# A change to a kernel

A Trainium2 kernel in raw Bass. Each change is traced through the code before it is run; then its result is given, and at the end why.

## The inputs

From the reference program:

~~~python
D_MODEL = 1024
BATCH = 1
SEQ = 256
DEPTH = 2
BLOCK = 128
EPS = 1e-6
ROPE_BASE = 10000.0
MLA_HEADS = 8
MLA_NOPE = 64
MLA_ROPE = 32
MLA_V = 64
MLA_Q_RANK = 384
MLA_KV_RANK = 256
RET_HEADS = 8
RET_DK = 64
RET_DV = 128
SWA_HEADS = 16
SWA_KV_HEADS = 2
SWA_DIM = 64
WINDOW = 128
SB_HEADS = 8
SB_DIM = 64
D_FF = 3584
N_EXPERTS = 8
TOP_K = 2
MOE_BLOCK = 256
AB_SPLITS = (MLA_Q_RANK, MLA_KV_RANK, MLA_ROPE, RET_HEADS * RET_DK, RET_HEADS * RET_DK, RET_HEADS * RET_DV, RET_HEADS * RET_DV)
AB_IN = sum(AB_SPLITS)
AB_MIX = MLA_HEADS * MLA_V + RET_HEADS * RET_DV
CD_SPLITS = (SWA_HEADS * SWA_DIM, SWA_KV_HEADS * SWA_DIM, SWA_KV_HEADS * SWA_DIM, SB_HEADS * SB_DIM, SB_HEADS * SB_DIM, SB_HEADS * SB_DIM)
CD_IN = sum(CD_SPLITS)
CD_MIX = SWA_HEADS * SWA_DIM + SB_HEADS * SB_DIM
kernel_name = "hybrid_mla_retention_swa_stickbreak_moe"
_drawn_inputs = setup_inputs
def setup_inputs(seed: int = 0) -> dict:
    key = jax.random.key(seed)
    ks = iter(jax.random.split(key, 32))
    NE = (DEPTH + 1) // 2
    NO = DEPTH // 2
    def w(shape, fan_in):
        return jax.random.normal(next(ks), shape, jnp.float32) * (fan_in ** -0.5)
    def gain(shape):
        return 1.0 + 0.02 * jax.random.normal(next(ks), shape, jnp.float32)
    return {
        'x': jax.random.normal(next(ks), (BATCH, SEQ, D_MODEL), jnp.float32),
        'ab_norm': gain((NE, D_MODEL)),
        'ab_w_in': w((NE, D_MODEL, AB_IN), D_MODEL),
        'mla_q_norm': gain((NE, MLA_Q_RANK)),
        'mla_w_uq': w((NE, MLA_Q_RANK, MLA_HEADS * (MLA_NOPE + MLA_ROPE)), MLA_Q_RANK),
        'mla_kv_norm': gain((NE, MLA_KV_RANK)),
        'mla_w_ukv': w((NE, MLA_KV_RANK, MLA_HEADS * (MLA_NOPE + MLA_V)), MLA_KV_RANK),
        'ret_gn': gain((NE, RET_HEADS * RET_DV)),
        'ab_w_out': w((NE, AB_MIX, D_MODEL), AB_MIX),
        'ffn_norm': gain((NE, D_MODEL)),
        'ffn_w_gate': w((NE, D_MODEL, D_FF), D_MODEL),
        'ffn_w_up': w((NE, D_MODEL, D_FF), D_MODEL),
        'ffn_w_down': w((NE, D_FF, D_MODEL), D_FF),
        'cd_norm': gain((NO, D_MODEL)),
        'cd_w_in': w((NO, D_MODEL, CD_IN), D_MODEL),
        'swa_sinks': 0.5 * jax.random.normal(next(ks), (NO, SWA_HEADS), jnp.float32),
        'cd_w_out': w((NO, CD_MIX, D_MODEL), CD_MIX),
        'moe_norm': gain((NO, D_MODEL)),
        'moe_router': w((NO, D_MODEL, N_EXPERTS), D_MODEL),
        'moe_w_gate': w((NO, N_EXPERTS, D_MODEL, D_FF), D_MODEL),
        'moe_w_up': w((NO, N_EXPERTS, D_MODEL, D_FF), D_MODEL),
        'moe_w_down': w((NO, N_EXPERTS, D_FF, D_MODEL), D_FF),
        'final_norm': gain((D_MODEL,)),
    }
def setup_inputs(seed=0):
    import zlib
    import numpy as np
    out = dict(_drawn_inputs(seed))
    spreads = {}
    factors = {'mla_q_norm': 8.0,
     'mla_kv_norm': 3.275,
     'ret_gn': 3.955,
     'cd_norm': 3.147,
     'swa_sinks': 26.665,
     'final_norm': 7.989,
     'ffn_norm': 3.0,
     'moe_norm': 4.513}
    for name, (base, spread) in spreads.items():
        noise = np.random.default_rng([zlib.crc32(name.encode()), seed]).standard_normal(out[name].shape)
        drawn = base * np.exp(spread * noise) if base else spread * noise
        out[name] = __import__('jax').numpy.asarray(drawn.astype(out[name].dtype))
    for name, factor in factors.items():
        out[name] = (out[name] * factor).astype(out[name].dtype)
    return out
~~~

## The kernel

This version passes the check below. Parts that the changes do not touch are left out, as marked.

~~~python
from contextlib import ExitStack
import concourse.bass as bass
from concourse import mybir
F32 = mybir.dt.float32
F32R = mybir.dt.float32r
I32 = mybir.dt.int32
ALU = mybir.AluOpType
ACT = mybir.ActivationFunctionType
AX = mybir.AxisListType.X
P = 128
TB = 2
D = 1024
# ... lines 13 to 15 left out
Q_RANK, KV_RANK, ROPE = 384, 256, 32
RET_H, RET_DK, RET_DV = 8, 64, 128
AB_IN = 3744
A_KV, A_KR, A_RQK, A_RV, A_RG = 384, 640, 672, 1696, 2720
# ... lines 20 to 31 left out
IN_CH = 8
UNIT = 1024
NBUF = 4
SLOT = 2048
SLOT_BYTES = SLOT * 4
U_AB_IN = 0
U_AB_OUT = U_AB_IN + 4 * IN_CH
U_FFN = U_AB_OUT + KM
U_CD_IN = U_FFN + 12 * NFC
U_CD_OUT = U_CD_IN + 4 * IN_CH
# ... lines 42 to 58 left out
def trunk(nc, x, consts, decay_t, ab_w_in, w_uq, w_ukv, ab_w_out, f_gate, f_up, f_down,
          cd_w_in, cd_w_out, router, m_gate, m_up, m_down, moe_gain, final_gain, out):
    with ExitStack() as ctx:
# ... lines 62 to 68 left out
        ARENA = CONST_OFF + (CONST_BYTES + 63) // 64 * 64 + 1024
# ... lines 70 to 77 left out
        w_hi = place("w_hi", [P, NBUF, UNIT], F32R, at=SPLIT_AT)
        w_lo = place("w_lo", [P, NBUF, UNIT], F32R, at=SPLIT_AT + 16384)
# ... lines 80 to 88 left out
        rT = place("rT", [P, 8, 256], at=ARENA + 16384)
        proj = place("proj", [P, TB, AB_IN], at=ARENA + 24576)
        mix = place("mix", [P, TB, MIX], at=ARENA + 54528)
        latT = place("latT", [P, 5, 256], at=ARENA + 66816)
        rope_t = place("rope_t", [P, 1024], at=ARENA + 71936)
        gn_t = place("gn_t", [P, 256], at=ARENA + 76032)
        assert ARENA + 77056 <= 229344 - base
        decay = place("decay", [P, RET_H, 256], at=XT_AT)
# ... lines 97 to 113 left out
        mix1 = place("mix1", [P, TB, MIX], at=ARENA + 54528)
        sb_buf = [[place(f"sb_{n}{i}", [P, 384], at=SPLIT_AT + 1536 * (3 * j + i)) for i in range(3)]
                  for j, n in enumerate(("abs", "sp", "t", "a"))]
        xe_hi = place("xe_hi", [P, KD, CAP], F32R, at=XT_AT)
        xe_lo = place("xe_lo", [P, KD, CAP], F32R, at=XT_AT + 8192)
        eh = [place(f"eh{i}", [P, FC], at=ARENA + 2048 * i) for i in range(2)]
        hT_hi = place("hT_hi", [P, 4, CAP], F32R, at=ARENA + 4096)
        hT_lo = place("hT_lo", [P, 4, CAP], F32R, at=ARENA + 6144)
        g_moe_row = place("g_moe_row", [P, D], at=XT_AT + 12288)
        y_hi = place("y_hi", [P, D], F32R, at=ARENA + 8192)
        y_lo = place("y_lo", [P, D], F32R, at=XT_AT + 4096)
        gate_sums = place("gate_sums", [P, 256], at=CONST_OFF + 4 * CONST_AT["cos_m"] // 32 * 32 + 32)
        pick = place("pick", [P, TB, CAP], at=ARENA + 12288)
        pick_g = place("pick_g", [P, TB, CAP], at=ARENA + 13312)
        pickT = place("pickT", [P, TB, P], F32R, at=ARENA + 14336)
        rt = place("rt", [P, 1024], at=ARENA + 15360)
        cnt_i = place("cnt_i", [P, 2], I32, at=ARENA + 19456)
        fgain = place("fgain", [P, D], at=CONST_OFF + 4 * CONST_AT["causal"])
        router_sb = place("router_sb", [P, KD, NE], at=SMALL + 768)
        ss, rms, rstd = small[:, 0:2], small[:, 2:4], small[:, 4:6]
        ss4, rs4, ri4 = small[:, 8:12], small[:, 12:16], small[:, 16:20]
        mx, nm, sm = small[:, 20:52], small[:, 52:84], small[:, 84:116]
        snk, rsm = small[:, 116:148], small[:, 148:180]
        pb = [ctx.enter_context(nc.psum_tensor(f"bank{i}", [P, 512], F32))[:, :] for i in range(8)]
        def sem(name):
            return ctx.enter_context(nc.semaphore(name))
        slot_full = [sem(f"slot_full{s}") for s in range(MOE_SLOTS)]
        hi_ready, split_ready, unit_used = (sem(n) for n in ("hi_ready", "split_ready", "unit_used"))
        dve_step, act_step = sem("dve_step"), sem("act_step")
        tables_in = sem("tables_in")
        consts_in, x_in, decay_in, router_in, gain_in, g_moe_in, rows_scaled, out_done = (
            sem(n) for n in ("consts_in", "x_in", "decay_in", "router_in", "gain_in", "g_moe_in", "rows_scaled",
                             "out_done"))
        sq_done, rms_done, rstd_done, xn_done, xT_banked, xT_hi_done, xT_done, h_done = (
            sem(n) for n in ("sq_done", "rms_done", "rstd_done", "xn_done", "xT_banked", "xT_hi_done",
                             "xT_done", "h_done"))
# ... lines 150 to 158 stand in the diff
            sem(n) for n in ("s_banked", "nm_done", "exp_done", "pT_banked", "pT_done", "pv_done"))
        mla_out = sem("mla_out")
        ret_banked, ret_decayed, ret_out, gn_var, gn_sd, gn_out = (
            sem(n) for n in ("ret_banked", "ret_decayed", "ret_out", "gn_var", "gn_sd", "gn_out"))
        f_silu, f_prod, f_hi_done, f_lo_done = (
            sem(n) for n in ("f_silu", "f_prod", "f_hi_done", "f_lo_done"))
        kdup_done, cT_banked, cT_act, cT_dve, sink_in, sink_exp, swa_out = (
            sem(n) for n in ("kdup_done", "cT_banked", "cT_act", "cT_dve", "sink_in", "sink_exp", "swa_out"))
        z_banked, ln_done, sp_done, acc_banked, t_done, a_done, sb_pv = (
            sem(n) for n in ("z_banked", "ln_done", "sp_done", "acc_banked", "t_done", "a_done",
                             "sb_pv"))
        sb_out = sem("sb_out")
        logits_banked, shifted, exp_logits, sel_done, pos_banked, count_done, moe_done = (
            sem(n) for n in ("logits_banked", "shifted", "exp_logits", "sel_done", "pos_banked", "count_done",
                             "moe_done"))
        pick_done, y_hi_done, pickT_done = (sem(n) for n in ("pick_done", "y_hi_done", "pickT_done"))
        prep_done, gather_banked, gather_hi, gathered, pgt_banked, pgt_done, e_silu, e_prod, h_banked, \
            hT_done, hT_lo_done, y_done, sc_banked, sc_done = (
                sem("e_" + n) for n in ("prep", "gather_banked", "gather_hi", "gathered", "pgt_banked",
                                        "pgt_done", "silu", "prod", "h_banked", "hT", "hT_lo", "y",
                                        "sc_banked", "sc_done"))
        posm = rt[:, 0:16].rearrange("p (e t) -> p e t", t=TB)
        gate = rt[:, 16:32].rearrange("p (e t) -> p e t", t=TB)
        place_gate = rt[:, 440:441]
        class Steps:
            def __init__(self, sem, eng=None):
                self.sem, self.n, self.eng = sem, 0, eng
            def __call__(self, ins):
                self.n += 1
                ins.then_inc(self.sem, 1)
            def settle(self):
                self.eng.wait_ge(self.sem, self.n)
        vs, as_ = Steps(dve_step), Steps(act_step)
        def f32(ap):
            return ap.bitcast(F32)
        def bc(ap, n, at=1):
# ... lines 195 to 197 left out
        def mm3(out_, a_hi, a_lo, b_hi, b_lo, first, last, **kw):
            nc.tensor.matmul(out_, a_hi, b_hi, start=first, stop=False, **kw)
            nc.tensor.matmul(out_, a_hi, b_lo, start=False, stop=False, **kw)
            return nc.tensor.matmul(out_, a_lo, b_hi, start=False, stop=last, **kw)
        def hi_unit(act, src, buf, width, full, unit):
            act.wait_ge(*full)
            act.wait_ge(unit_used, unit + 1)
            nc.scalar.activation(w_hi[:, buf, 0:width], src, ACT.Copy).then_inc(hi_ready, 1)
# ... lines 206 to 209 left out
        class InProj:
            def __init__(self, layer, w, cols, dst, unit0, loads0):
                self.layer, self.cols, self.dst, self.unit0 = layer, cols, dst, unit0
                self.width = cols // IN_CH
# ... lines 214 to 223 left out
            def evac(self, act, i, jj):
                act.wait_ge(unit_used, self.unit0 + 8 * i + 4 * jj + 4 + NBUF)
                for tb in range(TB):
                    ins = nc.scalar.activation(
                        self.dst[:, tb, bass.ds(i * (2 * self.width) + jj * self.width, self.width)],
                        pb[2 * jj + tb][:, 0:self.width], ACT.Copy, scale=rstd[:, tb:tb + 1])
                ins.then_inc(proj_done, 1)
            def act(self, act):
# ... lines 232 to 234 left out
                with act.Fori(0, IN_CH // 2 - 1) as i:
# ... lines 236 to 239 left out
                n = IN_CH // 2 - 1
# ... lines 241 to 248 left out
            def dve(self, dve):
# ... lines 250 to 252 left out
                with dve.Fori(1, IN_CH // 2) as i:
                    for jj in range(2):
                        self.lo(dve, i, jj)
            def pe(self, pe):
                w = self.width
                with pe.Fori(0, IN_CH // 2) as i:
                    for jj in range(2):
                        pe.wait_ge(proj_done, IN_CH * self.layer + 2 * i + jj + 1)
                        for u in range(4):
# ... lines 262 to 271 left out
                            ins.then_inc(unit_used, 1)
# ... lines 273 to 277 left out
            def loads_rest(self, sp):
                with sp.Fori(1, IN_CH // 2) as i:
# ... lines 280 to 283 left out
        ab = InProj(0, ab_w_in, AB_IN, proj, U_AB_IN, 0)
        cd = InProj(1, cd_w_in, CD_IN, proj1, U_CD_IN, 12)
        def sums_of_squares(act, use, by_block):
# ... lines 287 to 292 left out
            nc.scalar.activation(rms, ss, ACT.Sqrt, bias=const("eps", 0, 1), scale=1.0 / D).then_inc(rms_done, 1)
        def inverse_rms(dve, use):
            dve.wait_ge(rms_done, use + 1)
            nc.vector.reciprocal(rstd, rms).then_inc(rstd_done, 1)
        def turned_act(act, use, gain, dst):
            for k in range(KD):
                act.wait_ge(xT_banked, 4 * use + k // 2 + 1)
                nc.scalar.activation(dst[:, k, :], norm_bank(use, k), ACT.Copy,
                                     scale=const(gain, k, k + 1)).then_inc(xT_hi_done, 1)
        def turned_dve(dve, use, gain):
            for k in range(KD):
                dve.wait_ge(xT_hi_done, KD * use + (k // 2) * 2 + 2)
                nc.vector.scalar_tensor_tensor(
                    out=xT_lo[:, k, :], in0=norm_bank(use, k), scalar=const(gain, k, k + 1),
                    in1=f32(xT_hi[:, k, :]), op0=ALU.mult, op1=ALU.subtract).then_inc(xT_done, 1)
# ... lines 308 to 325 left out
        def mix_pe(pe, layer, src):
# ... lines 327 to 339 left out
            unit0 = U_CD_OUT if layer else U_AB_OUT
            for k in range(KM):
                pe.wait_ge(mixT_done, KM * layer + k + 1)
                pe.wait_ge(split_ready, unit0 + k + 1)
                for tb in range(TB):
                    for n in range(2):
                        t = slice(tb * P, tb * P + P)
                        w = slice(n * 512, n * 512 + 512)
                        ins = mm3(pb[2 * tb + n], mixT_hi[:, k, t], mixT_lo[:, k, t],
                                  w_hi[:, k % NBUF, w], w_lo[:, k % NBUF, w], k == 0, k == KM - 1)
                ins.then_inc(unit_used, 1)
# ... lines 351 to 356 left out
        def mix_act(act, layer, gain):
            def out_hi(k):
                s, before = OUT_SLOTS[layer][k // 2], OUT_BEFORE[layer][k // 2]
                hi_unit(act, out_src(layer, k), k % NBUF, UNIT, (slot_full[s], 16 * (before + 1)),
                        (U_CD_OUT if layer else U_AB_OUT) + k)
            out_hi(0)
            out_hi(1)
            for b in range(6):
                act.wait_ge(mixT_banked, 6 * layer + b + 1)
                for k in (2 * b, 2 * b + 1):
                    nc.scalar.activation(mixT_hi[:, k, :], pb[MIX_BANKS[b]][:, (k % 2) * 256:(k % 2) * 256 + 256],
                                         ACT.Copy, scale=const(gain, k, k + 1)).then_inc(mixT_hi_done, 1)
# ... lines 369 to 371 left out
        def mix_dve(dve, layer, gain, before_sums):
            unit0 = U_CD_OUT if layer else U_AB_OUT
            def out_lo(k):
                lo_unit(dve, out_src(layer, k), k % NBUF, UNIT, unit0 + k)
            out_lo(0)
            out_lo(1)
            for b in range(6):
                dve.wait_ge(mixT_hi_done, KM * layer + 2 * b + 2)
                for k in (2 * b, 2 * b + 1):
                    nc.vector.scalar_tensor_tensor(
                        out=mixT_lo[:, k, :], in0=pb[MIX_BANKS[b]][:, (k % 2) * 256:(k % 2) * 256 + 256],
                        scalar=const(gain, k, k + 1), in1=f32(mixT_hi[:, k, :]), op0=ALU.mult,
# ... lines 384 to 388 left out
            dve.wait_ge(unit_used, unit0 + KM + NBUF)
# ... lines 390 to 395 left out
        class Softmax:
            def __init__(self, heads, first, q, k, v, bias, coef, sinks, turn_banks, out_at):
                self.turn_banks = turn_banks
                self.heads, self.first, self.q, self.k, self.v = heads, first, q, k, v
# ... lines 400 to 424 left out
            def pe_step(self, pe, i):
                if i < self.heads:
                    self.scores(pe, i)
                if 1 <= i <= self.heads:
                    self.turn(pe, i - 1)
                if 2 <= i < self.heads + 2:
                    self.values(pe, i - 2)
            def dve_step(self, dve, i):
                if i < self.heads:
                    self.maximum(dve, i)
                if 1 <= i <= self.heads and self.turned_by_dve(i - 1):
                    self.turned_ready(dve, i - 1)
                    nc.vector.tensor_copy(pT_sb[(i - 1) % 2], self.turned_bank(i - 1)).then_inc(pT_done, 1)
            def maximum(self, dve, i):
# ... lines 439 to 442 left out
                vs(nc.vector.scalar_tensor_tensor(out=s_sb[i % 2], in0=self.bias, scalar=self.coef(i),
                                                  in1=pb[i % 2][:, 0:384], op0=ALU.mult, op1=ALU.add))
                vs.settle()
                vs(nc.vector.tensor_reduce(mx[:, 2 * i:2 * i + 1], s_sb[i % 2][:, 0:P], AX, ALU.max))
                vs(nc.vector.tensor_reduce(mx[:, 2 * i + 1:2 * i + 2], s_sb[i % 2][:, P:384], AX, ALU.max))
                vs.settle()
                m = mx[:, 2 * i:2 * i + 2]
                if self.sinks is None:
                    ins = nc.vector.tensor_scalar(nm[:, 2 * i:2 * i + 2], m, -1.0, None, ALU.mult)
                else:
                    ins = nc.vector.tensor_scalar(nm[:, 2 * i:2 * i + 2], m, self.sinks[:, i:i + 1], -1.0,
                                                  ALU.max, ALU.mult)
                ins.then_inc(nm_done, 1)
            def act_step(self, act, i):
                if i < self.heads:
# ... lines 458 to 465 left out
                if 1 <= i <= self.heads and not self.turned_by_dve(i - 1):
                    self.turned_ready(act, i - 1)
                    nc.scalar.activation(pT_sb[(i - 1) % 2], self.turned_bank(i - 1), ACT.Copy).then_inc(pT_done, 1)
            def turned_by_dve(self, i):
                return self is swa and i % 4 in DVE_TURNS
            def turned_bank(self, i):
                return pb[self.turn_banks[i % len(self.turn_banks)]][:, 0:384]
            def turned_ready(self, eng, i):
                n = self.first + i
                eng.wait_ge(pT_banked, n + 1)
                if n >= 2:
                    eng.wait_ge(pv_done, n - 1)
        def quad_at(bank, i):
            return tuple(bank[:, tb * 256 + (i % 4) * 64:tb * 256 + (i % 4) * 64 + 64] for tb in range(TB))
        DVE_TURNS = (0, 2)
        def half_rows(i):
            return slice((i % 2) * 64, (i % 2) * 64 + 64)
        QK_BANKS = (2, 7)
        MLA_BANKS = (7, 3)
        mla = Softmax(MLA_H, 0, lambda i: qT[0:MLA_D, i, :], lambda i: kT[0:MLA_D, i, :],
                      lambda i, t: kvh[:, t, i * 128 + NOPE:i * 128 + 128], const("causal"), lambda i: 1.0, None, (2,),
                      lambda i: quad_at(pb[MLA_BANKS[i // 4]], i))
        swa = Softmax(SWA_H, MLA_H, lambda i: cT[half_rows(i), i // 2, :],
                      lambda i: cT[half_rows(i), 8 + i // 8, :],
                      lambda i, t: proj1[:, t, C_SV + (i // 8) * 64:C_SV + (i // 8) * 64 + 64], const("dist"),
                      lambda i: -2.0 ** (-8.0 * (i + 1) / SWA_H), const("sinks"), (2,),
                      lambda i: quad_at(pb[3 + i // 4 % 2], i))
        def l0_act(act):
            act.wait_ge(proj_done, IN_CH + 2)
            for tb in range(TB):
                as_(nc.scalar.activation(mix[:, tb, 0:Q_RANK], proj[:, tb, 0:Q_RANK], ACT.Square,
                                         accum_out=ss4[:, tb:tb + 1]))
                as_(nc.scalar.activation(mix[:, tb, Q_RANK:A_KR], proj[:, tb, A_KV:A_KR], ACT.Square,
                                         accum_out=ss4[:, 2 + tb:3 + tb]))
            as_.settle()
            nc.scalar.activation(rs4[:, 0:2], ss4[:, 0:2], ACT.Sqrt, bias=const("eps", 0, 1),
                                 scale=1.0 / Q_RANK).then_inc(lat_rms, 1)
            nc.scalar.activation(rs4[:, 2:4], ss4[:, 2:4], ACT.Sqrt, bias=const("eps", 0, 1),
                                 scale=1.0 / KV_RANK).then_inc(lat_rms, 1)
            for tb in range(TB):
# ... lines 506 to 527 stand in the diff
                    kcat[:, tb, :].rearrange("p (h d) -> p h d", d=MLA_D)[:, :, 0:NOPE],
                    kvh[:, tb, :].rearrange("p (h d) -> p h d", d=128)[:, :, 0:NOPE], ACT.Copy)
            ins.then_inc(nope_done, 1)
            for dst, banked, done, scale in ((qT, q_banked, qT_done, MLA_D ** -0.5), (kT, k_banked, kT_done, 1.0)):
                for part in range(2):
                    act.wait_ge(banked, part + 1)
                    for b in range(2):
                        i = 4 * part + 2 * b
                        ins = nc.scalar.activation(dst[0:MLA_D, i:i + 2, :].rearrange("p h t -> p (h t)"),
                                                   pb[QK_BANKS[b]][0:MLA_D, :], ACT.Copy, scale=scale)
                    ins.then_inc(done, 1)
            for i in range(MLA_H + 1):
                mla.act_step(act, i)
                if i == 3:
                    act.wait_ge(gn_var, 1)
                    nc.scalar.activation(gn_t[:, 128:144],
                                         gn_t[:, 96:128].rearrange("p (g s) -> p g s", s=2)[:, :, 1], ACT.Sqrt,
                                         bias=const("eps", 0, 1)).then_inc(gn_sd, 1)
        def rope(x_, cos, sin, half, a, b, out_, heads=None):
            vs(nc.vector.tensor_tensor(a, x_, cos, ALU.mult))
            vs(nc.vector.tensor_tensor(b[:, :, 0:half], x_[:, :, half:2 * half], sin[:, :, 0:half], ALU.mult))
            vs(nc.vector.tensor_tensor(b[:, :, half:2 * half], x_[:, :, 0:half], sin[:, :, half:2 * half],
                                       ALU.mult))
            vs.settle()
            if heads is not None:
# ... lines 553 to 572 stand in the diff
                           bc(const("cos_r", 64 * tb, 64 * tb + 64), 16), bc(const("sin_r", 64 * tb, 64 * tb + 64), 16),
                           32, rqk[:, tb, :].rearrange("p (h d) -> p h d", d=64),
                           rope_t.rearrange("p (h d) -> p h d", d=64),
                           rqk[:, tb, :].rearrange("p (h d) -> p h d", d=64))
                ins.then_inc(rqk_done, 1)
                dve.wait_ge(rqk_done, tb + 1)
            rot_r(0)
            rot_r(1)
            for tb in range(TB):
                ins = rope(proj[:, tb, A_KR:A_RQK].unsqueeze(1), bc(const("cos_m", 32 * tb, 32 * tb + 32), 1),
                           bc(const("sin_m", 32 * tb, 32 * tb + 32), 1), 16, t3[:, 2 * tb:2 * tb + 1, :],
                           t3[:, 2 * tb + 1:2 * tb + 2, :],
                           kcat[:, tb, :].rearrange("p (h d) -> p h d", d=MLA_D)[:, :, NOPE:MLA_D], heads=MLA_H)
                ins.then_inc(kcat_done, 1)
                dve.wait_ge(kcat_done, tb + 1)
            dve.wait_ge(qh_done, 1)
            for tb in range(TB):
                xq = qh[:, tb, :].rearrange("p (h d) -> p h d", d=MLA_D)[:, :, NOPE:MLA_D]
                ins = rope(xq, bc(const("cos_m", 32 * tb, 32 * tb + 32), 8),
# ... lines 592 to 604 stand in the diff
                if i >= 2:
                    dve.wait_ge(ret_out, i - 1)
                nc.vector.tensor_tensor(s_sb[i % 2][:, 0:256], pb[i % 2][:, 0:256], decay[:, i, :],
                                        ALU.mult).then_inc(ret_decayed, 1)
                nc.vector.tensor_tensor(s_sb[i % 2][:, 256:384], pb[i % 2][:, 256:384], decay[:, i, 0:P],
# ... lines 610 to 624 stand in the diff
                    vs(nc.vector.reciprocal(gn_t[:, 144:160], gn_t[:, 128:144]))
                    vs.settle()
                for g in range(g0, g0 + 4):
                    tb, i = groups[g]
                    nc.vector.tensor_scalar(mix[:, tb, 512 + i * P:512 + i * P + P], ret_o(g),
                                            gn_t[:, 96 + 2 * g:97 + 2 * g], gn_t[:, 144 + g:145 + g],
                                            ALU.subtract, ALU.mult).then_inc(gn_out, 1)
            def gated(tb):
                dve.wait_ge(gn_out, RET_H * (tb + 1))
                dve.wait_ge(silu_rg, TB)
                ins = nc.vector.tensor_tensor(mix[:, tb, 512:MIX], mix[:, tb, 512:MIX], proj[:, tb, A_RG:AB_IN],
                                              ALU.mult)
                vs(ins)
            def mla_quad(m):
                dve.wait_ge(pv_done, 4 * m + 4)
                vs(nc.vector.reciprocal(rsm[:, 8 * m:8 * m + 8], sm[:, 8 * m:8 * m + 8]))
                vs.settle()
                r2 = rsm[:, 8 * m:8 * m + 8].rearrange("p (h t) -> p h t", t=TB)
                for tb in range(TB):
                    ins = nc.vector.tensor_tensor(
                        mix[:, tb, 256 * m:256 * m + 256].rearrange("p (h d) -> p h d", d=64),
# ... lines 646 to 669 stand in the diff
                    for k in range(3):
                        ins = nc.tensor.matmul(pb[3 + 2 * nh + tb][:, 0:384], latT[:, k, tb * P:tb * P + P],
                                               ring[4 + nh][:, k * 384:k * 384 + 384], start=k == 0, stop=k == 2)
            ins.then_inc(qkv_banked, 1)
            pe.wait_ge(slot_full[6], 16)
            for nh in range(2):
                for tb in range(TB):
                    for k in range(2):
                        ins = nc.tensor.matmul(pb[(7, 0, 1, 2)[2 * nh + tb]], latT[:, 3 + k, tb * P:tb * P + P],
                                               ring[6][:, k * 1024 + nh * 512:k * 1024 + nh * 512 + 512],
                                               start=k == 0, stop=k == 1)
            ins.then_inc(qkv_banked, 1)
            pe.wait_ge(qh_done, 1)
            pe.wait_ge(rqk_done, 2)
            for b in range(8):
                for tb in range(TB):
# ... lines 686 to 692 stand in the diff
                for i in range(4 * part, 4 * part + 4):
                    for tb in range(TB):
                        c0 = (i % 2) * 256 + tb * P
                        ins = nc.tensor.transpose(pb[QK_BANKS[i % 4 // 2]][0:MLA_D, c0:c0 + P],
                                                  src[:, tb, i * MLA_D:i * MLA_D + MLA_D], const("ident"))
                ins.then_inc(banked, 1)
            def ret_values(i):
                pe.wait_ge(ret_decayed, 2 * i + 2)
                o0, o1 = (pb[3 + 2 * tb + i // 4][:, (i % 4) * P:(i % 4) * P + P] for tb in range(TB))
                v0, v1 = (proj[:, tb, A_RV + i * P:A_RV + i * P + P] for tb in range(TB))
                a = s_sb[i % 2]
                nc.tensor.matmul(o0, a[:, 0:P], v0, start=True, stop=True)
                nc.tensor.matmul(o1, a[:, P:256], v0, start=True, stop=False)
                nc.tensor.matmul(o1, a[:, 256:384], v1, start=False, stop=True).then_inc(ret_out, 1)
            for i in range(RET_H + 1):
                if i < RET_H:
                    if i >= 2:
                        pe.wait_ge(ret_decayed, 2 * i - 2)
                    r = half_rows(i)
                    nc.tensor.matmul(pb[i % 2][:, 0:256], rT[r, 4 + i // 2, 0:P], rT[r, i // 2, :],
                                     start=True, stop=True)
                    nc.tensor.matmul(pb[i % 2][:, 256:384], rT[r, 4 + i // 2, P:256], rT[r, i // 2, P:256],
                                     start=True, stop=True).then_inc(ret_banked, 1)
                if i >= 1:
                    ret_values(i - 1)
                if i == 1:
                    pe.wait_ge(qrope_done, 2)
                    turn_heads(qh, 0, q_banked)
                if i == 3:
                    pe.wait_ge(qT_done, 1)
                    turn_heads(qh, 1, q_banked)
                if i == 5:
                    pe.wait_ge(qT_done, 2)
                    pe.wait_ge(nope_done, 1)
                    pe.wait_ge(kcat_done, 2)
                    turn_heads(kcat, 0, k_banked)
# ... lines 729 to 738 left out
        def l1_act(act):
            for r in range(0, 9, 2):
                act.wait_ge(cT_banked, r + 1)
                nc.scalar.activation(cT[:, 2 * r:2 * r + 2, :].rearrange("p b t -> p (b t)"), pb[r % 8], ACT.Copy,
                                     scale=0.125 if r in (0, 2, 6) else 1.0).then_inc(cT_act, 1)
            def ln_part(i):
# ... lines 745 to 749 left out
                as_.settle()
                as_(nc.scalar.activation(b, b, ACT.Exp, scale=-1.0))
                as_.settle()
# ... lines 753 to 758 left out
            def quad_out(bank, m, col, done):
                nc.scalar.activation(mix1[:, :, col + 256 * m:col + 256 * m + 256],
                                     bank.rearrange("p (b c) -> p b c", b=TB), ACT.Copy).then_inc(done, 1)
# ... lines 762 to 778 left out
        def l1_dve(dve):
            dve.wait_ge(proj_done, 2 * IN_CH + 2)
# ... lines 781 to 784 left out
            for r in range(1, 9, 2):
# ... lines 786 to 789 left out
                else:
                    ins = nc.vector.tensor_scalar(o, pb[r], 0.125, None, ALU.mult)
                ins.then_inc(cT_dve, 1)
            def softplus(i):
# ... lines 794 to 799 left out
                vs.settle()
                v = sp_.rearrange("p (b q) -> p b q", q=P)[:, 0:3:2, :]
                nc.vector.tensor_tensor(v, v, bc(const("before"), 2), ALU.mult).then_inc(sp_done, 1)
# ... lines 803 to 823 left out
            vs.settle()
            vs(nc.vector.reciprocal(rsm[:, 0:n2], sm[:, 0:n2]))
            dve.wait_ge(swa_out, 4)
            vs.settle()
            r2 = rsm[:, 0:n2].rearrange("p (h t) -> p h t", t=TB)
            for tb in range(TB):
                o = mix1[:, tb, 0:SWA_H * HD].rearrange("p (h d) -> p h d", d=HD)
                ins = nc.vector.tensor_tensor(o, o, bc(r2[:, :, tb], HD, 2), ALU.mult)
            ins.then_inc(mix_done, 1)
        def l1_pe(pe):
            pe.wait_ge(proj_done, 2 * IN_CH + 2)
# ... lines 835 to 915 left out
        def f_gate_up(pe, kind, c, first):
            b0 = 0 if kind == "g" else 2
            for u in range(4):
# ... lines 919 to 928 left out
                ins.then_inc(unit_used, 1)
        G_LAST = U_FFN + 8 + 12 * (NFC - 2)
        def f_down_pe(pe, first, start, stop, fT_hi=fT_hi, fT_lo=fT_lo):
            for t in range(4):
# ... lines 933 to 938 left out
                ins.then_inc(unit_used, 1)
        def f_silu_act(act, c, g_end):
            act.wait_ge(unit_used, g_end + NBUF)
# ... lines 942 to 945 left out
        def f_round(act, c):
            act.wait_ge(f_prod, 2 * c + 2)
            nc.scalar.activation(fT_last_hi if isinstance(c, int) and c == NFC - 1 else fT_hi, fg, ACT.Copy).then_inc(f_hi_done, 1)
        def f_prod_dve(dve, c, u_end):
            dve.wait_ge(unit_used, u_end + NBUF)
            for b in range(2):
                dve.wait_ge(f_silu, 2 * c + b + 1)
                v = fg[:, 2 * b:2 * b + 2, :].rearrange("p j t -> p (j t)")
                nc.vector.tensor_tensor(v, v, pb[2 + b], ALU.mult).then_inc(f_prod, 1)
# ... lines 955 to 975 left out
        def ffn_dve(dve):
# ... lines 977 to 994 left out
            dve.wait_ge(unit_used, U_CD_IN + NBUF)
# ... lines 996 to 1026 left out
        def m_used(kind, c, q):
            return unit_used, UPE * q + (U_MOE + 4 * items.index((kind, c)) + 4 + NBUF)
# ... lines 1029 to 1058 left out
        def m_units(item):
            n0 = 4 * items.index(item)
            return [(n // 2, n % 2, n, n % NBUF) for n in range(n0, n0 + 4)]
# ... lines 1062 to 1067 left out
        def gather_act(act, r, q):
            act.wait_ge(gather_banked, 2 * q + (r + 1))
            nc.scalar.activation(xe_hi[:, 4 * r:4 * r + 4, :].rearrange("p k t -> p (k t)"), pb[2 + r],
                                 ACT.Copy).then_inc(gather_hi, 1)
# ... lines 1072 to 1089 left out
        def prepare_gates(dve, e, part):
            for tb in range(TB):
                nc.vector.tensor_scalar(pick_g[:, tb, :], const("iota", CAP * part, CAP * part + CAP),
                                        posm[:, one(e), tb], gate[:, one(e), tb], ALU.is_equal,
                                        ALU.mult).then_inc(prep_done, 1)
        LAST = NFC - 1
        def moe_act(act, part):
# ... lines 1097 to 1100 left out
            def turned(c, q):
                act.wait_ge(h_banked, 7 * q + (c + 2))
                nc.scalar.activation(hT_hi.rearrange("p j t -> p (j t)"), pb[6], ACT.Copy).then_inc(hT_done, 1)
            def outputs(q):
# ... lines 1105 to 1107 left out
                for n in range(2):
                    nc.scalar.activation(y_hi[:, n * 512:n * 512 + 512], pb[4 + n], ACT.Copy,
                                         scale=place_gate).then_inc(y_hi_done, 1)
            def expert(e, q, last):
                for c in range(1, NFC):
# ... lines 1113 to 1115 left out
                    if c == 1:
                        act.wait_ge(pgt_banked, q + 1)
                        nc.scalar.activation(gate_sums, pb[7][:, 0:256], ACT.Copy,
# ... lines 1119 to 1124 left out
                if last:
# ... lines 1126 to 1144 left out
        def moe_dve(dve, part):
            def product(c, q):
                dve.wait_ge(*m_used("u", c, q))
                dve.wait_ge(e_silu, 7 * q + (c + 1))
                nc.vector.tensor_tensor(eh[c % 2], eh[c % 2], pb[2 * (c % 2) + 1], ALU.mult).then_inc(e_prod, 1)
# ... lines 1150 to 1154 left out
            def outputs_rest(q):
                for n in range(2):
                    w = slice(n * 512, n * 512 + 512)
                    dve.wait_ge(y_hi_done, 2 * q + (n + 1))
                    ins = nc.vector.scalar_tensor_tensor(out=y_lo[:, w], in0=pb[4 + n], scalar=place_gate,
                                                         in1=f32(y_hi[:, w]), op0=ALU.mult, op1=ALU.subtract)
# ... lines 1161 to 1166 left out
            def expert(e, q, last):
                for c in range(1, NFC):
# ... lines 1169 to 1180 left out
                    if c == 1 and not last:
# ... lines 1182 to 1189 left out
                if not last:
# ... lines 1191 to 1194 left out
                if not last:
# ... lines 1196 to 1212 left out
        def moe_pe(pe, part):
            def gate_up(kind, c, q):
                bank = pb[2 * (c % 2) + (kind == "u")]
                for m, u, n, buf in m_units((kind, c)):
# ... lines 1217 to 1222 left out
                    ins.then_inc(unit_used, 1)
# ... lines 1224 to 1231 left out
            def down(c, q):
# ... lines 1233 to 1235 left out
                for m, u, n, buf in m_units(("d", c)):
# ... lines 1237 to 1242 left out
                    ins.then_inc(unit_used, 1)
# ... lines 1244 to 1251 left out
            def expert(q, last):
# ... lines 1253 to 1267 left out
                if last:
# ... lines 1269 to 1317 left out
        def route_dve(dve):
            for k in range(KD):
                dve.wait_ge(xT_banked, 12 + k // 2 + 1)
                nc.vector.tensor_scalar(xT32[:, k, :], norm_bank(3, k), const("g_moe", k, k + 1), None,
                                        ALU.mult).then_inc(xT_hi_done, 1)
# ... lines 1323 to 1325 left out
            for tb in range(TB):
                vs(nc.vector.tensor_scalar(lg[:, tb * NE:tb * NE + NE], pb[tb][:, 0:NE],
                                           rstd[:, tb:tb + 1], None, ALU.mult))
            vs.settle()
# ... lines 1330 to 1336 left out
            vs.settle()
            for tb in range(TB):
                e2 = eq[:, 64 * tb:64 * tb + 64]
                vs(nc.vector.tensor_tensor(e2, e2, const("lower8"), ALU.mult))
                nc.vector.tensor_scalar(shf[:, tb * NE:tb * NE + NE], lg[:, tb * NE:tb * NE + NE],
                                        lmax[:, tb:tb + 1], None, ALU.subtract).then_inc(shifted, 1)
            vs.settle()
            vs(nc.vector.tensor_tensor(gt, gt, eq, ALU.add))
            vs.settle()
            vs(nc.vector.tensor_reduce(rank, gt.rearrange("p (j i) -> p j i", i=NE), AX, ALU.add))
            vs.settle()
            nc.vector.tensor_scalar(sel, rank, 2.0, None, ALU.is_lt).then_inc(sel_done, 1)
            dve.wait_ge(g_moe_in, 16)
            for tb in range(TB):
                nc.vector.scalar_tensor_tensor(out=xn[:, tb, :], in0=h[:, tb, :], scalar=rstd[:, tb:tb + 1],
                                               in1=g_moe_row, op0=ALU.mult, op1=ALU.mult).then_inc(rows_scaled, 1)
            dve.wait_ge(sel_done, 1)
            dve.wait_ge(pos_banked, 1)
            vs(nc.vector.scalar_tensor_tensor(out=pos1, in0=pb[5][:, 0:16], scalar=1.0, in1=sel, op0=ALU.add,
                                              op1=ALU.mult))
            vs(nc.vector.tensor_reduce(cmax, pb[5][:, 16:24], AX, ALU.max))
            vs.settle()
            for tb in range(TB):
                vs(nc.vector.tensor_scalar(posm[:, 0:NE, tb], pos1[:, tb * NE:tb * NE + NE], -1.0, None, ALU.add))
            vs.settle()
# ... lines 1362 to 1364 left out
        def gates(dve):
            dve.wait_ge(exp_logits, 1)
            vs(nc.vector.tensor_tensor(num, ex, sel, ALU.mult))
            vs.settle()
            vs(nc.vector.tensor_reduce(den, num.rearrange("p (t e) -> p t e", e=NE), AX, ALU.add))
            vs.settle()
            vs(nc.vector.reciprocal(rden, den))
            vs.settle()
            for tb in range(TB):
                vs(nc.vector.tensor_scalar(gate[:, 0:NE, tb], num[:, tb * NE:tb * NE + NE], rden[:, tb:tb + 1],
                                           None, ALU.mult))
            vs.settle()
# ... lines 1377 to 1383 left out
        def _(sp):
# ... lines 1385 to 1390 left out
            for nh in range(2):
                sp.dma_start(ring[4 + nh][:, 0:1152].rearrange("p (k n) -> p k n", k=3),
                             w_uq[0].rearrange("(k p) n -> p k n", p=P)[:, :, nh * 384:nh * 384 + 384]).then_inc(
                                 slot_full[4 + nh], 16)
# ... lines 1395 to 1406 left out
            sp.wait_ge(unit_used, U_AB_OUT + NBUF)
            sp.dma_start(decay, decay_t).then_inc(decay_in, 16)
            sp.wait_ge(qkv_banked, 1)
            for i in range(4, 6):
                out_load(ab_w_out, 0, i)
            for kind, i0 in (("g", 0), ("u", 2)):
                for half in range(2):
                    sp.wait_ge(split_ready, U_AB_OUT + 2 * (i0 + half) + 2)
                    f_load(sp, kind, 0, half)
            for kind in "gdu":
                for half in range(2):
                    done = {"g": U_FFN, "d": U_AB_OUT + 8, "u": U_FFN + 4}[kind] + 2 * half + 2
# ... lines 1419 to 1435 left out
            for i, done in enumerate((d6 + 2, d6 + 4, None, U_CD_IN + 26, U_CD_IN + 28, U_CD_IN + 30)):
                if done is None:
                    sp.wait_ge(qkv_banked, 2)
# ... lines 1439 to 1444 left out
            sp.wait_ge(unit_used, U_CD_OUT + NBUF)
# ... lines 1446 to 1449 left out
            for s, last in ((4, 2), (5, 4)):
                sp.wait_ge(split_ready, U_CD_OUT + last)
# ... lines 1452 to 1455 left out
            for s, last in ((6, 6), (0, 8), (1, 10), (2, 12)):
                sp.wait_ge(split_ready, U_CD_OUT + last)
# ... lines 1458 to 1465 left out
        def _(act):
# ... lines 1467 to 1492 left out
            nc.scalar.activation(rms, ss, ACT.Sqrt, bias=const("eps", 0, 1), scale=1.0 / D).then_inc(rms_done, 1)
        @block.tensor
        def _(pe):
            pe.sem_inc(unit_used, NBUF)
# ... lines 1497 to 1513 left out
        def _(dve):
# ... lines 1515 to 1519 left out
            dve.sem_inc(proj_done, 2)
# ... lines 1521 to 1530 left out
            for tb in range(TB):
                nc.vector.tensor_scalar(xn[:, tb, :], h[:, tb, :], rstd[:, tb:tb + 1], None,
                                        ALU.mult).then_inc(xn_done, 1)
# ... lines 1534 to 1545 left out
            nc.vector.reciprocal(rstd, rms).then_inc(rstd_done, 1)
            dve.wait_ge(rstd_done, 5)
            for tb in range(TB):
                nc.vector.scalar_tensor_tensor(out=xn[:, tb, :], in0=h[:, tb, :], scalar=rstd[:, tb:tb + 1],
                                               in1=fgain, op0=ALU.mult, op1=ALU.mult).then_inc(xn_done, 1)
def shape_tables(np):
# ... lines 1552 to 1582 left out
    lg = np.log1p(-(2.0 ** (-5.0 - np.arange(RET_H))))
# ... lines 1584 to 1616 left out
~~~

## The check

Each version is built for the chip and then run in the instruction-level simulator with its race detector on. The run must end, and the outputs must be finite and agree with the reference within bounds. A version can fail by a data race, a semaphore race, a deadlock, NaN or inf, wrong values, a read of memory that it has not written, or a refusal by the build. The simulator fills memory that was never written with NaN and refuses most reads of bytes that still belong to an earlier tile.

## Change 1, to the kernel above

~~~diff
--- before.py
+++ after.py
@@ -150,9 +150,9 @@
         proj_done = sem("proj_done")
         mix_done, mixT_banked, mixT_hi_done, mixT_done, outp_banked = (
             sem(n) for n in ("mix_done", "mixT_banked", "mixT_hi_done", "mixT_done", "outp_banked"))
-        lat_rms, lat_scaled, lat_banked, latT_done, qkv_banked, qh_done, kvh_done, nope_done, qrope_done, \
+        lat_rms, lat_inverse, lat_banked, latT_done, qkv_banked, qh_done, kvh_done, nope_done, qrope_done, \
             kcat_done, rqk_done, q_banked, k_banked, r_banked, qT_done, kT_done, rT_done, silu_rg = (
-                sem(n) for n in ("lat_rms", "lat_scaled", "lat_banked", "latT_done", "qkv_banked", "qh_done",
+                sem(n) for n in ("lat_rms", "lat_inverse", "lat_banked", "latT_done", "qkv_banked", "qh_done",
                                  "kvh_done", "nope_done", "qrope_done", "kcat_done", "rqk_done", "q_banked",
                                  "k_banked", "r_banked", "qT_done", "kT_done", "rT_done", "silu_rg"))
         s_banked, nm_done, exp_done, pT_banked, pT_done, pv_done = (
@@ -506,22 +506,20 @@
                 nc.scalar.activation(proj[:, tb, A_RG:AB_IN], proj[:, tb, A_RG:AB_IN],
                                      ACT.Silu).then_inc(silu_rg, 1)
             act.wait_ge(qkv_banked, 1)
+            act.wait_ge(lat_inverse, 1)
             for nh in range(2):
                 for tb in range(TB):
                     ins = nc.scalar.activation(qh[:, tb, nh * 384:nh * 384 + 384],
-                                               pb[3 + 2 * nh + tb][:, 0:384], ACT.Copy)
+                                               pb[3 + 2 * nh + tb][:, 0:384], ACT.Copy,
+                                               scale=ri4[:, tb:tb + 1])
             ins.then_inc(qh_done, 1)
             act.wait_ge(qkv_banked, 2)
             for nh in range(2):
                 for tb in range(TB):
                     ins = nc.scalar.activation(kvh[:, tb, nh * 512:nh * 512 + 512],
-                                               pb[(7, 0, 1, 2)[2 * nh + tb]], ACT.Copy)
+                                               pb[(7, 0, 1, 2)[2 * nh + tb]], ACT.Copy,
+                                               scale=ri4[:, 2 + tb:3 + tb])
             ins.then_inc(kvh_done, 1)
-            act.wait_ge(r_banked, 1)
-            for b in range(4):
-                ins = nc.scalar.activation(rT[:, 2 * b:2 * b + 2, :].rearrange("p h t -> p (h t)"),
-                                           pb[3 + b], ACT.Copy)
-            ins.then_inc(rT_done, 1)
             act.wait_ge(kvh_done, 1)
             for tb in range(TB):
                 ins = nc.scalar.activation(
@@ -553,20 +551,14 @@
                 a, b = (t[:, 0, :].unsqueeze(1).to_broadcast([P, heads, 2 * half]) for t in (a, b))
             return nc.vector.tensor_tensor(out_, a, b, ALU.add)
         def l0_dve(dve):
-            dve.wait_ge(lat_rms, 2)
-            vs(nc.vector.reciprocal(ri4, rs4))
-            vs.settle()
-            for tb in range(TB):
-                nc.vector.tensor_scalar(proj[:, tb, 0:Q_RANK], proj[:, tb, 0:Q_RANK], ri4[:, tb:tb + 1], None,
-                                        ALU.mult).then_inc(lat_scaled, 1)
-                nc.vector.tensor_scalar(proj[:, tb, A_KV:A_KR], proj[:, tb, A_KV:A_KR], ri4[:, 2 + tb:3 + tb],
-                                        None, ALU.mult).then_inc(lat_scaled, 1)
-            dve.wait_ge(unit_used, U_AB_OUT + NBUF)
             dve.wait_ge(lat_banked, 1)
             for b in range(5):
-                ins = nc.vector.tensor_scalar(latT[:, b, :], pb[b // 2][:, (b % 2) * 256:(b % 2) * 256 + 256],
+                ins = nc.vector.tensor_scalar(latT[:, b, :], pb[4 + b // 2][:, (b % 2) * 256:(b % 2) * 256 + 256],
                                               const("g_lat", b, b + 1), None, ALU.mult)
             ins.then_inc(latT_done, 1)
+            dve.wait_ge(lat_rms, 2)
+            nc.vector.reciprocal(ri4, rs4).then_inc(lat_inverse, 1)
+            dve.wait_ge(unit_used, U_AB_OUT + NBUF)
             t3 = rope_t.rearrange("p (a n) -> p a n", n=32)
             def rot_r(tb):
                 ins = rope(proj[:, tb, A_RQK:A_RV].rearrange("p (h d) -> p h d", d=64),
@@ -592,13 +584,25 @@
                            bc(const("sin_m", 32 * tb, 32 * tb + 32), 8), 16, t3[:, 0:8, :], t3[:, 8:16, :], xq)
                 ins.then_inc(qrope_done, 1)
                 dve.wait_ge(qrope_done, tb + 1)
+            for b in range(4):
+                dve.wait_ge(r_banked, b + 1)
+                ins = nc.vector.tensor_copy(rT[:, 2 * b:2 * b + 2, :].rearrange("p h t -> p (h t)"), pb[3 + b])
+            ins.then_inc(rT_done, 1)
             groups = [(tb, i) for tb in range(TB) for i in range(RET_H)]
             def ret_o(g):
                 tb, i = groups[g]
                 return pb[3 + 2 * tb + i // 4][:, (i % 4) * P:(i % 4) * P + P]
-            def statistics(i0):
-                for g in [*range(i0, i0 + 4), *range(RET_H + i0, RET_H + i0 + 4)]:
+            def statistics(heads):
+                for g in [tb * RET_H + i for tb in range(TB) for i in heads]:
                     vs(nc.vector.bn_stats(gn_t[:, 6 * g:6 * g + 6], ret_o(g)))
+            def variances(heads, last):
+                vs.settle()
+                for g in [tb * RET_H + i for tb in range(TB) for i in heads]:
+                    ins = nc.vector.bn_aggr(gn_t[:, 96 + 2 * g:98 + 2 * g], gn_t[:, 6 * g:6 * g + 6])
+                    if not last or g < len(groups) - 1:
+                        vs(ins)
+                if last:
+                    ins.then_inc(gn_var, 1)
             dve.wait_ge(decay_in, 16)
             for i in range(RET_H):
                 dve.wait_ge(ret_banked, i + 1)
@@ -610,15 +614,10 @@
                                         ALU.mult).then_inc(ret_decayed, 1)
                 if i == RET_H - 2:
                     dve.wait_ge(ret_out, 4)
-                    statistics(0)
+                    statistics(range(4))
+                if i == RET_H - 1:
+                    variances(range(4), False)
             dve.wait_ge(ret_out, RET_H)
-            def variances():
-                vs.settle()
-                for g in range(len(groups)):
-                    ins = nc.vector.bn_aggr(gn_t[:, 96 + 2 * g:98 + 2 * g], gn_t[:, 6 * g:6 * g + 6])
-                    if g < len(groups) - 1:
-                        vs(ins)
-                ins.then_inc(gn_var, 1)
             def normalised(g0):
                 if g0 == 0:
                     dve.wait_ge(gn_sd, 1)
@@ -646,24 +645,26 @@
                         pb[MLA_BANKS[m]][:, 256 * tb:256 * tb + 256].rearrange("p (h d) -> p h d", d=64),
                         bc(r2[:, :, tb], 64, 2), ALU.mult)
                 ins.then_inc(mix_done if m else mla_out, 1)
-            between = {0: [lambda: statistics(4)], 1: [variances],
-                       4: [lambda: normalised(0)], 5: [lambda: normalised(4)],
-                       6: [lambda: normalised(8), lambda: gated(0)],
-                       7: [lambda: normalised(12), lambda: mla_quad(0), lambda: gated(1)]}
+            between = {0: [lambda: statistics(range(4, 6))], 1: [lambda: statistics(range(6, 8))],
+                       2: [lambda: variances(range(4, 8), True)],
+                       4: [lambda: normalised(0), lambda: normalised(4)], 5: [lambda: gated(0)],
+                       6: [lambda: normalised(8), lambda: normalised(12)],
+                       7: [lambda: gated(1), lambda: mla_quad(0)]}
             for i in range(MLA_H):
                 mla.dve_step(dve, i)
                 for part in between.get(i, []):
                     part()
             mla_quad(1)
         def l0_pe(pe):
-            pe.wait_ge(lat_scaled, 4)
+            pe.wait_ge(proj_done, 4)
             for b in range(5):
                 c0 = b * P
                 for tb in range(TB):
-                    ins = nc.tensor.transpose(pb[b // 2][:, (b % 2) * 256 + tb * P:(b % 2) * 256 + tb * P + P],
+                    ins = nc.tensor.transpose(pb[4 + b // 2][:, (b % 2) * 256 + tb * P:(b % 2) * 256 + tb * P + P],
                                               proj[:, tb, c0:c0 + P], const("ident"))
             ins.then_inc(lat_banked, 1)
             pe.wait_ge(latT_done, 1)
+            pe.wait_ge(proj_done, IN_CH + 2)
             for nh in range(2):
                 pe.wait_ge(slot_full[4 + nh], 16)
                 for tb in range(TB):
@@ -686,7 +687,8 @@
                     c0 = (b % 2) * 256 + tb * P
                     ins = nc.tensor.transpose(pb[3 + b // 2][:, c0:c0 + P], rqk[:, tb, b * P:b * P + P],
                                               const("ident"))
-            ins.then_inc(r_banked, 1)
+                if b % 2:
+                    ins.then_inc(r_banked, 1)
             pe.wait_ge(rT_done, 1)
             pe.wait_ge(kvh_done, 1)
             def turn_heads(src, part, banked):
~~~

### Trace

1. The hunks, in order.
   - Semaphores: `lat_scaled` becomes `lat_inverse`.
   - l0_act: `qh` and `kvh` copies take `scale=ri4[...]` after `lat_inverse`. The `r_banked` wait and the four `rT` copies leave ScalarE.
   - l0_dve start: the scaling of `proj` goes, `latT` is read from banks 4 to 6, and the reciprocal and the `unit_used` wait come later.
   - l0_dve middle: VectorE writes `rT` from banks 3 to 6, one `r_banked` count per bank. `statistics` and `variances` take head lists.
   - Retention loop: heads 0 to 3 are aggregated at i = 7. `between` is reordered.
   - l0_pe: latent transposes start at `proj_done` 4 and go to banks 4 to 6. A later wait asks `proj_done` 10. `r_banked` rises on each odd b.

2. Are the latent columns complete at `proj_done` 4? VectorE starts the count with `dve.sem_inc(proj_done, 2)`, and each `evac` adds 1 for 3744/8 = 468 columns in both token blocks. Count 4 means two evacuations, columns 0 to 935; the five transposes read columns 0 to 639. On TensorE the preceding loop has already waited for 2*3+1+1 = 8. ScalarE may still be evacuating columns 2808 onward, which are other bytes.

3. Could a transpose collide with the last evacuations? Those read `pb[2 * jj + tb]`, banks 0 to 3. The transposes write `pb[4 + b // 2]`: b = 0 and 1 in bank 4, 2 and 3 in bank 5, 4 in bank 6. The Trainium skill's PSUM page makes two engines in one bank and quadrant a hardware error, and these banks are disjoint. The next matmuls write banks 3 to 6 after `latT_done` 1 (banks 4 to 6 read) and `proj_done` 10 (bank 3 evacuated); the kv matmuls write 7, 0, 1, 2 behind the same wait. The earlier use of banks 4 to 6 through `norm_bank` is in left-out lines, but its results feed the in-projection that TensorE has already issued.

4. Does VectorE write `latT` too early now that `unit_used` is awaited later? `lat_banked` is raised by a TensorE transpose after all 32 in-projection units, and the skill's TensorE page states that matmuls complete in program order. `latT` covers ARENA+66816 to 71936; `mix`, the Square scratch, ends at 54528+12288 = 66816, and `proj` ends at 54528. ScalarE's squares and evacuations are therefore clear of it. `rope` still comes behind the `unit_used` wait.

5. Is the deferred scale the same mathematics? The gain acts on latent features inside `latT`. The inverse rms is one number per token, and tokens are the partitions of the `qh` and `kvh` outputs. `ss4[:, tb]` holds q and `ss4[:, 2 + tb]` holds kv, matching `ri4[:, tb:tb + 1]` and `ri4[:, 2 + tb:3 + tb]`. The shared key part, columns 640 to 671, was never scaled before and is not now. A [P,1] scale on a Copy is already the form `evac` uses with `rstd`.

6. Is `ri4` written before it is read? ScalarE raises `lat_rms` twice, then reaches `qkv_banked` 1 and `lat_inverse` 1. VectorE waits `lat_banked`, writes `latT`, waits `lat_rms` 2, and its reciprocal raises `lat_inverse`. TensorE's matmuls need `latT_done` and all evacuations, neither of which depends on `lat_inverse`. There is no cycle, and the kv copies follow on the same queue.

7. What went with the removed `act.wait_ge(r_banked, 1)`? ScalarE may now write the nope part of `kcat` while TensorE still reads `rqk`. Could they alias? Their placements are left out. VectorE writes the rope part of `kcat` directly after `rot_r(1)`, without waiting for the `rqk` transposes, so an overlap would already race. The following `qT` writes wait on `q_banked`, which TensorE raises after the `rqk` transposes. `kvh` itself is guarded by `kvh_done`.

8. `rT` on VectorE: TensorE increments at b = 1, 3, 5, 7, giving 1 to 4; VectorE waits b+1 and copies bank 3+b to blocks 2b and 2b+1. For b = 0 it reads bank 3 while TensorE writes 4; for b = 3 it reads bank 6 after count 4. ScalarE's `qh` reads of banks 3 to 6 ended before the transposes, by `qh_done`. Retention results overwrite these banks only after `rT_done` 1. VectorE reaches the copies after the q rope, which needs `qh_done`; TensorE needs `rqk_done` 2, raised earlier still. No loop forms.

9. Statistics: at i = 6, `ret_out` 4 covers heads 0 to 3 in banks 3 and 5, while TensorE writes heads 4 onward in banks 4 and 6. At i = 7 `variances(range(4), False)` settles first and aggregates groups 0-3 and 8-11. After `ret_out` 8, heads 4-5 and 6-7 get their statistics, then `variances(range(4, 8), True)` settles and ends at g = 15, the one instruction raising `gn_var`. All 16 groups are aggregated exactly once; stats fill columns 0 to 95, aggregates 96 to 127. VectorE is a strict FIFO, so `gn_var` follows the earlier aggregates.

10. Does the new timing of `gn_var` deadlock? ScalarE waits for it after `act_step` 3, which needs `nm_done` of head 3. VectorE raises `gn_var` after `dve_step` 2, before head 3. VectorE waits `gn_sd` only after `dve_step` 4; ScalarE's steps up to 3 need nothing beyond that point. That circle stays open.

11. Reordered `between`: `normalised` still runs 0, 4, 8, 12. `gated(0)` at step 5 needs `gn_out` 8, already issued at step 4; `gated(1)` at step 7 needs 16, issued at step 6. MLA heads 4 to 7 write bank 3, which held groups 0 to 3. Their normalisation stays at step 4, before the scores of head 6 are consumed; TensorE's guard is in left-out lines, but its condition is met no later than before. `mla_quad(0)` reads bank 7 after `pv_done` 4, and no later MLA head uses that bank. `mla_out` now follows `gated(1)`, which only strengthens what it promises, and `mix_done` remains last.

12. Forecast weighing: no fault was followed through to a failure. The riskiest new access is the early latent transpose into banks 4 to 6, closed by the evacuations staying in banks 0 to 3 and by `pe.wait_ge(proj_done, IN_CH + 2)` before bank 3 is reused. The residual risk lies in unseen placements and the unseen TensorE guard on bank 3. The version should pass.

Verdict before the run: it passes the check (chance of passing: 88 in 100).

### Result

The version passed the check.

## Why change 1 passed

A near version failed with a data race:

~~~text
PsumBankConflict: PSUM bank conflict (core 0): PE WRITE(bank3) and the earlier Activation READ(bank3) both use PSUM bank 3, partitions 0-31, and nothing orders them: the earlier instruction is Activation instruction #59 and engine PE is only synchronized with Activation instructions through #55.
Prior Instruction I-1247 : ACT Activation out=[dt.float32@proj_75_set+7020:[[7488, 128], [1, 468]]] in=[dt.float32@bank3_set:[[512, 128], [1, 468]], 0, dt.float32@small_71_set+5:[[256, 128], [1, 1]], 0] func=ActivationFunctionType.Copy  update:S[proj_done]++1
[cut]
~~~

From that version to this one:

~~~diff
--- before.py
+++ after.py
@@ -665,4 +665,5 @@
             ins.then_inc(lat_banked, 1)
             pe.wait_ge(latT_done, 1)
+            pe.wait_ge(proj_done, IN_CH + 2)
             for nh in range(2):
                 pe.wait_ge(slot_full[4 + nh], 16)
~~~

The place most easily broken is bank 3. The change starts the latent transposes at `pe.wait_ge(proj_done, 4)` instead of after `lat_scaled`, which rose only after ScalarE's squares and therefore after every evacuation of the in-projection. `evac` reads `pb[2 * jj + tb]`, banks 0 to 3, and the last one (jj = 1, tb = 1) reads bank 3. The transposes go to banks 4 to 6, so they cannot meet it, but the query matmuls write `pb[3 + 2 * nh + tb]`, first bank 3, and `latT_done` says nothing about ScalarE's last evacuations.

`pe.wait_ge(proj_done, IN_CH + 2)` asks for 10: the 2 from `dve.sem_inc(proj_done, 2)` plus all eight evacuations. The near version lacks only this line. Its message names a TensorE write to bank 3 against a ScalarE Copy that reads bank 3 with 468 columns, scaled from `small`, and updates `proj_done`: its offset 7020 is 3744 + 7 * 468, which makes it the last evacuation. The message does not print the write, but the missing wait stands just before the query matmuls, whose first write goes to bank 3.

The deciding rule is in the message and in the Trainium skill's PSUM page: two engines in one bank and quadrant need an order. The same wait also covers the kv matmuls into banks 0, 1 and 2.

On a chip. No chip run of this version is shown, and a pass in the simulator leaves that open.

The trace in hindsight. The forecast was right. Step 3 decided it, naming the wait for 10 before bank 3 is reused; the near version's run confirms that risk. Step 6 says the matmuls "need `latT_done` and all evacuations", which the added wait makes true. The counts recompute: 468 columns, 936 covered by two evacuations, `mix` ending at 66816, `r_banked` reaching 4, sixteen groups aggregated once. Step 2's wait for 8, step 3's earlier use of banks 4 to 6, step 7's placements of `kcat` and `rqk`, and step 11's TensorE guard on bank 3 rested on left-out lines, in part or wholly; the pass settles those doubts for the simulator only.

To carry over. When a change lets TensorE start earlier by waiting for a partial count, check every later PSUM bank it writes against evacuations still pending on ScalarE, since the old, later wait may have ordered them too.
